# A change to a kernel

A Trainium2 kernel in Tile. Each change is traced through the code before it is run; then its result is given, and at the end why.

## The inputs

From the reference program:

~~~python
D_MODEL = 2048
BATCH = 1
SEQ = 256
DEPTH = 2
HEAD_DIM = 128
ROPE_THETA = 10000.0
BLOCK_Q = 128
EPS = 1e-6
NEG_INF = -1e30
A_HEADS = 8
A_KV_HEADS = 2
IDX_HEADS = 16
IDX_DIM = 128
IDX_TOPK = 256
CONV_CH = 1024
CONV_WIDTH = 31
C_HEADS = 8
N_BRANCH = 3
A_WIDTH = A_HEADS * HEAD_DIM
A_KV_WIDTH = A_KV_HEADS * HEAD_DIM
C_WIDTH = C_HEADS * HEAD_DIM
SPLITS = (A_WIDTH, A_KV_WIDTH, A_KV_WIDTH, A_WIDTH,
          IDX_HEADS * IDX_DIM, IDX_DIM, IDX_HEADS,
          2 * CONV_CH, CONV_CH,
          C_WIDTH, C_WIDTH, C_WIDTH, C_WIDTH,
          N_BRANCH * D_MODEL)
IN_WIDTH = sum(SPLITS)
kernel_name = "hybrid_dsa_conformer_stickbreak_block"
_drawn_inputs = setup_inputs
def setup_inputs(seed: int = 0) -> dict:
    key = jax.random.key(seed)
    ks = jax.random.split(key, 14)
    f32 = jnp.float32
    nrm = lambda k, shape, scale: jax.random.normal(k, shape, f32) * scale
    return {
        "x": nrm(ks[0], (BATCH, SEQ, D_MODEL), 1.0),
        "norm_w": 1.0 + nrm(ks[1], (DEPTH, D_MODEL), 0.02),
        "w_in": nrm(ks[2], (DEPTH, D_MODEL, IN_WIDTH), D_MODEL ** -0.5),
        "conv_w": nrm(ks[3], (DEPTH, CONV_WIDTH, 1, CONV_CH), CONV_WIDTH ** -0.5),
        "conv_b": nrm(ks[4], (DEPTH, CONV_CH), 0.01),
        "conv_ln_w": 1.0 + nrm(ks[5], (DEPTH, CONV_CH), 0.02),
        "conv_ln_b": nrm(ks[6], (DEPTH, CONV_CH), 0.01),
        "w_a_out": nrm(ks[7], (DEPTH, A_WIDTH, D_MODEL), A_WIDTH ** -0.5),
        "w_b_out": nrm(ks[8], (DEPTH, CONV_CH, D_MODEL), CONV_CH ** -0.5),
        "w_c_out": nrm(ks[9], (DEPTH, C_WIDTH, D_MODEL), C_WIDTH ** -0.5),
        "w_out": nrm(ks[10], (DEPTH, D_MODEL, D_MODEL), (2.0 * D_MODEL) ** -0.5),
        "final_norm_w": 1.0 + nrm(ks[11], (D_MODEL,), 0.02),
    }
def setup_inputs(seed=0):
    import zlib
    import numpy as np
    out = dict(_drawn_inputs(seed))
    spreads = {}
    factors = {'norm_w': 4.499, 'conv_b': 8.0, 'conv_ln_w': 8.0, 'conv_ln_b': 8.0, 'final_norm_w': 2.91}
    for name, (base, spread) in spreads.items():
        noise = np.random.default_rng([zlib.crc32(name.encode()), seed]).standard_normal(out[name].shape)
        drawn = base * np.exp(spread * noise) if base else spread * noise
        out[name] = __import__('jax').numpy.asarray(drawn.astype(out[name].dtype))
    for name, factor in factors.items():
        out[name] = (out[name] * factor).astype(out[name].dtype)
    return out
~~~

## The kernel

This version passes the check below. Parts that the changes do not touch are left out, as marked.

~~~python
from contextlib import ExitStack, contextmanager, nullcontext
from functools import partial
import concourse.bass as bass
import concourse.tile as tile
from concourse import mybir
from concourse._compat import with_exitstack
F32 = mybir.dt.float32
F32R = mybir.dt.float32r
AF = mybir.ActivationFunctionType
ALU = mybir.AluOpType
AX = mybir.AxisListType
P = 128
S = 256
NT = S // P
D = 2048
KD = D // P
CW = 1024
KC = CW // P
DEPTH = 2
NH = 8
NIH = 16
TOPK = 64
TAPS = 31
PRE = 2
LATER = 10
URGENT = 10 ** 6
PAD = TAPS - 1
EPS = 1e-6
NEG = -1e30
TAKEN = -3e38
SCALE = float(128 ** -0.5)
WI_SCALE = float(16 ** -0.5 * 128 ** -0.5)
O_QA, O_KA, O_VA, O_ZA = 0, 1024, 1280, 1536
O_QI, O_KI, O_WI = 2560, 4608, 4736
O_UA, O_UG, O_ZB = 4752, 5776, 6800
O_QC, O_KC, O_VC, O_ZC, O_G = 7824, 8848, 9872, 10896, 11920
P_CW, P_CB, P_LW, P_LB, P_END = 0, 248, 256, 264, 272
C_NW, C_ID, C_ONE, C_CB, C_SM, C_UP, C_COS, C_SIN, C_PR = (
    0, 32, 160, 288, 544, 672, 800, 1056, 1312)
C_END = C_PR + DEPTH * P_END
@with_exitstack
def trunk(ctx: ExitStack, tc: tile.TileContext, x, w_in, xt, w_a, w_b, w_c, w_out,
          fnw, consts, out):
    nc = tc.nc
    cp = ctx.enter_context(tc.tile_pool(name="consts", bufs=1))
    wp = ctx.enter_context(tc.tile_pool(name="weights", bufs=1))
    sp = ctx.enter_context(tc.tile_pool(name="slots", bufs=1))
    tp = ctx.enter_context(tc.tile_pool(name="temps", bufs=1))
    dp = ctx.enter_context(tc.tile_pool(name="scratch", bufs=1, space=bass.MemoryType.DRAM))
    ap = ctx.enter_context(tc.tile_pool(name="acc", bufs=2, space=bass.MemoryType.PSUM))
    mp = ctx.enter_context(tc.tile_pool(name="mm", bufs=2, space=bass.MemoryType.PSUM))
    cst = cp.tile([P, C_END], F32, name="cst")
    xin = x.rearrange("(t p) d -> p t d", p=P)
    first = [None]
    def queued():
        return tc.issue_after(first[0].ins) if first[0] is not None else nullcontext()
    x0n = cp.tile([P, C_ID + S], F32, name="x0n")
    idle = tp.tile([P, P], F32, tag="dg", bufs=1, name="idle")
    nc.vector.memset(idle, 0.0)
    eps = cp.tile([P, 1], F32, name="eps")
# ... lines 61 to 64 left out
    upper_r, ones_r = (cp.tile([P, P], F32R, name=n) for n in ("upper_r", "ones_r"))
    def heads(a, n):
        return a.unsqueeze(1).to_broadcast([a.shape[0], n, a.shape[-1]])
    smask2 = heads(cst[:, C_SM:C_SM + P], 2)
# ... lines 69 to 71 left out
    def nm(s):
        uid[0] += 1
        return f"{s}_{uid[0]}"
    def slot(dt=F32):
        return sp.tile([P, KC, S], dt, tag="s8", bufs=12, name=nm("s8"))
    def big():
        return [slot(), slot()]
    def at(b, k):
        return b[k // KC][:, k % KC, :]
    def parts(n, own=()):
        own = list(own)
        return own + [slot(F32R).rearrange("p (k w) t -> p k w t", w=2) for _ in range(n // 4 - len(own))]
    def part(b, i, k, n=1, ts=slice(0, S)):
        return b[k // 4][:, k % 4:k % 4 + n, i, ts]
    def hi(b, k, n=1, ts=slice(0, S)):
        return part(b, 0, k, n, ts)
    def lo(b, k, n=1, ts=slice(0, S)):
        return part(b, 1, k, n, ts)
    def split_at(b, k, n, src, ts=slice(0, S)):
        split(hi(b, k, n, ts), lo(b, k, n, ts), src)
    def mm_tile():
        return mp.tile([P, 1024], F32, tag="mm", name=nm("mm"))
    def acc_tile():
        return ap.tile([P, 2, 512], F32, tag="acc", name=nm("acc"))
    def t4():
        return tp.tile([P, 1024], F32, tag="t4", bufs=4, name=nm("t4"))
    def ev():
        return tp.tile([P, 512], F32, tag="ev", bufs=3, name=nm("ev"))
    def small(w=16, bufs=8):
        return tp.tile([P, w], F32, tag=f"sm{w}", bufs=bufs, name=nm("sm"))
# ... lines 102 to 104 left out
    def advance(e):
        try:
            e[1] = count[0] + next(e[0])
        except StopIteration:
            stages.remove(e)
    pending = []
    @contextmanager
    def behind():
        with tc.high_priority(), tc.issue_after(newest_parts[0].ins), tc.issue_after(newest_parts[1].ins):
            yield
    def step_on(e):
        with behind():
            try:
                e[0] = count[0] + next(e[1])
            except StopIteration:
                pending.remove(e)
    def settle():
        while pending:
            step_on(pending[0])
    def background(mm):
        while pending and pending[0][0] <= count[0]:
            step_on(pending[0])
        for e in stages[:2]:
            if e[1] <= count[0]:
                with tc.issue_after(mm.ins):
                    advance(e)
                break
    def start(gen):
        stages.append([gen, 0])
    def finish():
        while stages:
            advance(stages[0])
    hold = [False]
    def drain(after):
        if hold[0]:
            return
        while waiting and waiting[0][0] <= 0:
            with tc.issue_after(after.ins):
                for f in waiting.pop(0)[1]:
                    f()
            break
        for it in waiting:
            it[0] -= 1
    def flush():
        with tc.issue_after(newest_parts[1].ins):
            while waiting:
                for f in waiting.pop(0)[1]:
                    f()
    newest = [None]
    newest_parts = [None, None]
    def load_unit(w, k0, kn, segs, dst=None):
        n = sum(c for _, c in segs)
        raw = wp.tile([P, kn, n], F32, tag="raw", bufs=4, name=nm("raw"))
        if dst is None:
            dst = (wp.tile([P, kn, n], F32R, tag=t, bufs=3, name=nm(t)) for t in ("wh", "wl"))
# ... lines 160 to 176 left out
    def high(u):
        with tc.high_priority():
            newest_parts[0] = nc.scalar.copy(u[1], u[0])
    def low(u):
        with tc.high_priority():
            newest_parts[1] = sub = nc.vector.tensor_sub(u[2], u[0], u[1].bitcast(F32))
        drain(sub)
    def unit(*args, **kw):
        u = load_unit(*args, **kw)
        high(u)
        low(u)
        return u[1:]
    def mult(o, lhsT, rhs, start, stop):
        newest[0] = nc.tensor.matmul(o, lhsT, rhs, start=start, stop=stop, skip_group_check=True)
        return newest[0]
    def chunk_T(w, c0, n, act, nk):
        acc = acc_tile()
        nf = n // P
# ... lines 195 to 208 left out
    def away(srcs, tmp):
        n = len(srcs)
        tmp = tmp.rearrange("p (t b k i) -> p t b k i", b=4, k=4, i=32)
        z = dp.tile([n, 4, 32, 4, P], F32, tag="z", bufs=4, name=nm("z"))
        with tc.high_priority():
            for t, src in enumerate(srcs):
                nc.vector.transpose(tmp[:, t].rearrange("p b k i -> p k b i"),
                                    src.rearrange("p k (b c) -> p k b c", b=4, c=32))
            for a in range(4):
                nc.gpsimd.dma_start(z[:, :, :, a, :].rearrange("t b c e -> c (t b) e"),
                                    tmp[a * 32:(a + 1) * 32].rearrange("c t b k i -> c (t b) (k i)"))
        return z
    def back(z, y):
        nc.gpsimd.dma_start(y.rearrange("p (t a) k i -> p t (a k i)", a=4), z.rearrange("t b c a e -> (b c) t (a e)"))
    def turned(srcs, use, later=LATER, tmp=None):
        n = len(srcs)
        if tmp is None:
            tmp = tp.tile([P, n * 512], F32, tag="zt", bufs=1, name=nm("zt"))
        z = away([v.rearrange("p (k e) -> p k e", k=4) for v in srcs], tmp)
        def rest():
            y = tp.tile([P, n * 4, 4, 32], F32, tag="zy", bufs=1, name=nm("zy"))
            back(z, y)
            yield later - 2
            yield from use(y)
        pending.append([count[0] + 2, rest()])
    def by_feature(y):
        return y.rearrange("p u k i -> p k u i")
    def blocks(v):
        return v.rearrange("p k (u i) -> p k u i", i=32)
    def chunk_F(w, c0, act, nk, use, later=LATER):
        turned(chunk_N(w, [(c0, 512)], act, nk), use, later)
    def total(acc, dst):
        with tc.high_priority():
            nt = acc.shape[2] // 2
            nc.scalar.copy(dst, acc[:, :, nt:])
            nc.vector.tensor_add(dst, acc[:, :, :nt], dst)
    def summed(acc):
        nf = acc.shape[1]
        v = ev()[:, :nf * acc.shape[2] // 2]
        v3 = v.rearrange("p (f t) -> p f t", f=nf)
        total(acc, v3)
        return v, v3
    def chunk_first(act, units):
# ... lines 252 to 265 left out
        return [acc[:, t, :] for t in range(NT)]
    def token_products(accs, n, w_, act, k0, ku, nk, ts):
        for i, j in ((0, 0), (1, 0), (0, 1)):
            for t, acc in zip(ts, accs):
                for k in range(ku):
                    a = part(act, i, k0 + k, 1, slice(t * P, (t + 1) * P))[:, 0, :]
                    mm = mult(acc[:, :n], a, w_[j][:, k, :], k0 + k == 0 and i == 0 and j == 0,
                              k0 + k == nk - 1 and j == 1)
        return mm
    def token_accs():
        acc = acc_tile()
        return [acc[:, t, :] for t in range(NT)]
    def chunk_N(w, segs, act, nk, ku=2, accs=None, ks=None):
        n = sum(c for _, c in segs)
        if accs is None:
            accs = token_accs()
        for k0 in range(*(ks or (0, nk)), ku):
            background(token_products(accs, n, unit(w, k0, ku, segs), act, k0, ku, nk, range(NT)))
        return accs
    def rsqrt_mean(ssum, n, buf=None):
        w_ = ssum.shape[-1]
        if buf is None:
# ... lines 288 to 297 left out
    def warm_sqrt():
        d = small(1)
        tc.keep_in_program_order(nc.scalar.activation(d, eps, AF.Sqrt))
    def diag_cols(r):
        dg = tp.tile([P, S], F32, tag="dg", bufs=1, name=nm("dg"))
        with tc.high_priority(offset=URGENT):
            for t in range(NT):
                nc.vector.tensor_scalar(dg[:, t * P:(t + 1) * P], ident, r[:, t:t + 1], None, op0=ALU.mult)
        return dg
    def split(h, l, src):
        nc.scalar.copy(h, src)
        nc.vector.tensor_sub(l, src, h.bitcast(F32))
    def pair(n):
        return tuple(tp.tile([P, n], F32R, tag=t, bufs=1, name=nm(t)) for t in ("ph", "pl"))
    def rope_F(dst, y):
        s = t4().rearrange("p (u k i) -> p u k i", k=4, i=32)
        nc.scalar.copy(s[0:64], y[64:128])
        nc.scalar.copy(s[64:128], y[0:64])
        yield 1
        c, d = (v.rearrange("p (u i) -> p u i", i=32).unsqueeze(2).to_broadcast([P, S // 32, 4, 32])
                for v in (cos1, sin1))
        nc.vector.tensor_mul(y, y, c)
        nc.vector.tensor_mul(s, s, d)
        nc.vector.tensor_add(blocks(dst), by_feature(y), by_feature(s))
    def rope(acc, *dsts):
        a, a3 = summed(acc)
        nh, nt = a3.shape[1:]
# ... lines 325 to 341 left out
    def sigmoid_of(y):
        sg = t4().rearrange("p (u k i) -> p u k i", k=4, i=32)
        nc.scalar.activation(sg, y, AF.Sigmoid)
        return sg
    def gate(c0, o, b, w, hx, done=None):
        def use(k, y):
            sg = sigmoid_of(y)
            yield 1
            while done is not None and done.count(k // 4) < NT:
                advance(stages[0])
            nc.vector.tensor_mul(y, y, sg)
            nc.vector.tensor_mul(y, y, blocks(o[:, k:k + 4, :]).rearrange("p k u i -> p u k i"))
            split(blocks(hi(b, k, 4)), blocks(lo(b, k, 4)), by_feature(y))
        for k in range(0, KC, 4):
            chunk_F(w, c0 + k * P, hx, KD, partial(use, k), LATER + 2 if k else LATER - 1)
    def tap(yT, cv, pr, c, q):
        wq = pr[:, P_CW + c * TAPS + q:P_CW + c * TAPS + q + 1]
        o = cv[:, c, :]
        if q == 0:
            nc.vector.tensor_scalar(o, yT[:, c, 0:S], wq, pr[:, P_CB + c:P_CB + c + 1], op0=ALU.mult, op1=ALU.add)
        else:
            nc.vector.scalar_tensor_tensor(o, yT[:, c, q:q + S], wq, o, op0=ALU.mult, op1=ALU.add)
    def x_squares(xc, ssq, q, ts, offset=URGENT):
        n = xc[0].shape[-1]
        sq = ev()
        with tc.high_priority(offset=offset):
            for xt, t in zip(xc, ts):
                nc.scalar.activation(sq[:, :n], xt, AF.Square, accum_out=ssq[:, t, q:q + 1])
    def x_turn(xc, ps=None, k0=0, k1=4):
        if ps is None:
            ps = mm_tile().rearrange("p (k t) -> p k t", t=S)
        for kk in range(k0, k1):
            for i in range(NT):
                nc.tensor.transpose(ps[:, kk, i * P:(i + 1) * P], xc[:, i, kk * P:(kk + 1) * P], ident)
        return ps
    def x_parts(ps, xn, k, nw, n):
        xT, ux = xn
        xs = xT[k // KC][:, k % KC:k % KC + n, :]
        nc.vector.tensor_mul(xs, ps, nw[:, k:k + n].unsqueeze(2).to_broadcast([P, n, S]))
        split_at(ux, k, n, xs)
    def x_parts_F(xn, k, nw, y):
        xT, ux = xn
        xs = xT[k // KC][:, k % KC:k % KC + 4, :]
        nc.vector.tensor_mul(blocks(xs), by_feature(y), nw[:, k:k + 4].unsqueeze(2).unsqueeze(3).to_broadcast([P, 4, S // 32, 32]))
        split_at(ux, k, 4, xs)
        yield 0
    def ssq_total(ssq):
        s = small(2)[:, :ssq.shape[1]]
        with tc.high_priority(offset=URGENT):
            nc.vector.reduce_sum(s, ssq, axis=AX.X)
        return s
    x1 = dp.tile([NT, P, D], F32, name="x1")
    xn = (big(), parts(KD))
    def load_x(k, n=2):
        with tc.high_priority(offset=URGENT), queued():
            first[0] = nc.sync.dma_start(xn[0][k // KC][:, k % KC:k % KC + n, :], xt[:, C_ID + k * S:C_ID + (k + n) * S].rearrange("p (k t) -> p k t", t=S))
# ... lines 398 to 402 left out
    for layer in range(DEPTH):
# ... lines 404 to 407 left out
        hx = parts(KD)
        xT, ux = xn
        rb = tp.tile([P, S], F32, tag="rb", bufs=1, name=nm("rb"))
        seg = [[(O_UG, 512)], [(O_UA, 512)]]
        with tc.manual_schedule(engines={nc.vector.engine}), ExitStack() as order:
            def scale_x(i):
                k = i * 2
                xs = xT[k // KC][:, k % KC:k % KC + 2, :]
                if layer:
                    nc.vector.tensor_mul(xs, xs, heads(rb, 2))
                else:
                    for j in range(2):
                        nc.vector.scalar_tensor_tensor(xs[:, j, :], x_at(k + j), nw[:, k + j:k + j + 1], rb,
                                                       op0=ALU.mult, op1=ALU.mult)
                nc.scalar.copy(hi(hx, k, 2), xs)
            def low_x(i):
                k = i * 2
                xs = xT[k // KC][:, k % KC:k % KC + 2, :]
                nc.vector.tensor_sub(lo(hx, k, 2), xs, hi(hx, k, 2).bitcast(F32))
            def spread(dg):
                rps = mm_tile()
                with tc.high_priority(offset=URGENT), tc.issue_after(newest[0].ins):
                    nc.tensor.matmul(rps[:, :S], ones, dg, start=True, stop=True)
                nc.scalar.copy(rb, rps[:, :S])
            sgs = [ev() for _ in range(2)]
            def follow(k0):
                u = k0 // 2
                if u > 1:
                    scale_x(u - 2)
                if u > 2:
                    low_x(u - 3)
                if u == 4:
                    for t in range(NT):
                        nc.scalar.activation(sgs[t], ga[t], AF.Sigmoid, scale=state["r"][:, t:t + 1])
                root = total_square if layer == 0 else None
                return advance_units(k0)[0], root if u == 0 else (lambda: spread(state["dg"])) if u == 1 else None
            todo = [(k, 2, seg[0]) for k in range(0, KD, 2)] + [(k, 2, seg[1]) for k in range(0, KD, 2)]
            loaded, ready = [], []
            def load(n=1):
                for _ in range(n):
                    if todo:
                        loaded.append(load_unit(w, *todo.pop(0)))
            def convert(n=1):
                for _ in range(n):
                    if loaded:
                        u = loaded.pop(0)
                        high(u)
                        low(u)
                        ready.append(u)
            def advance_units(k0):
                load()
                convert()
                return next_unit(k0), None
            def next_unit(k0):
                _, wh, wl = ready.pop(0)
                return [(k0 + k, (wh[:, k, :], wl[:, k, :])) for k in range(wh.shape[1])]
            state = {}
            def x_at(k):
                return xT[k // KC][:, k % KC, :] if layer or k else x0n[:, C_ID:]
            def x_high(k):
                for j in range(k, k + 2):
                    nc.scalar.activation(hi(ux, j)[:, 0, :], x_at(j), AF.Copy, scale=nw[:, j:j + 1])
            def x_low(k):
                for j in range(k, k + 2):
                    nc.vector.scalar_tensor_tensor(lo(ux, j)[:, 0, :], x_at(j), nw[:, j:j + 1],
                                                   hi(ux, j)[:, 0, :].bitcast(F32), op0=ALU.mult, op1=ALU.subtract)
# ... lines 474 to 491 left out
            def step(k):
                x_high(k)
                high(loaded[0])
                x_low(k)
                low(loaded[0])
                ready.append(loaded.pop(0))
                for q in {4: (0,), 6: (2, 4), 8: (6,), 10: (8,), 12: (10, 12), 14: (14,)}.get(k, ()):
                    x_square(q)
            def total_square():
                ps = mm_tile()
                for t in range(NT):
                    nc.tensor.matmul(ps[:, t:t + 1], state["sum"][:, t * P:(t + 1) * P], ones[:, :1], start=True, stop=True)
                state["r"] = rsqrt_mean(ps[:, :NT], D)
                state["dg"] = diag_cols(state["r"])
# ... lines 506 to 524 left out
                    def between():
                        step(2)
                        load_x(6)
                        load()
# ... lines 529 to 540 left out
            def start_1(k0):
                if k0 == 6:
                    x_parts(x_turn(tail), xn, 12, nw, 4)
                if k0 == 14:
                    state["r"] = rsqrt_mean(ssq_total(ssq), D)
                    state["dg"] = diag_cols(state["r"])
                return advance_units(k0)
# ... lines 548 to 564 left out
        yT = sp.tile([P, KC, S + PAD], F32, tag="yT", bufs=1, name=nm("yT"))
        nc.vector.memset(yT[:, :, 0:PAD], 0.0)
        cv = slot()
        def taps(j, yT=yT, cv=cv, pr=pr):
            ops = []
            for c in range(j * 4, j * 4 + 4, 2):
                for q in range(TAPS):
                    for d in range(2):
                        ops.append(partial(tap, yT, cv, pr, c + d, q))
            while ops:
                n = 1 + (len(waiting) % 3 > 0)
                waiting.append([4, ops[:n]])
                ops = ops[n:]
        def use_u(j, y, yT=yT):
            nc.scalar.copy(blocks(yT[:, j * 4:j * 4 + 4, PAD:]), by_feature(y))
            taps(j)
            yield 0
# ... lines 582 to 596 left out
        qi0 = slot().rearrange("p a b -> p (a b)")
        ks = slot(F32R)
        ki = [ks[:, i:i + 1, :] for i in range(2)]
        hold[0] = True
        def use_i(h, e, y, qi=qi, qi0=qi0):
            nt = S - TOPK
            nc.vector.tensor_add(y[:, 4:6], y[:, 4:6], y[:, 6:8])
# ... lines 604 to 619 left out
        for h in range(0, NIH, 4):
# ... lines 621 to 637 left out
            with tc.high_priority():
                nc.scalar.copy(e, low_)
            turned([acc[:, 0, :], acc[:, 1, :]], partial(use_i, h, e), LATER + 1)
        kiT = sp.tile([P, 1, S], F32, tag="kiT", bufs=1, name=nm("kiT"))
        rope(chunk_T(w, O_KI, P, hx, KD), kiT)
        with tc.high_priority():
            split(*ki, kiT)
        va = [sp.tile([P, NT, 2 * P], F32R, tag=v, bufs=1, name=nm(v)) for v in ("vah", "val")]
        wi = small(NIH, 2)
        wi2 = tp.tile([P, NIH // 2], F32, tag="wi2", bufs=1, name=nm("wi2"))
        a = chunk_N(w, [(O_VA, 256), (O_WI, NIH)], hx, KD)
        for t in range(NT):
            with tc.high_priority():
                split(va[0][:, t, :], va[1][:, t, :], a[t][:, :256])
                ws = a[t][:, 256:256 + NIH]
                if t:
                    nc.scalar.mul(wi, ws, WI_SCALE)
                else:
                    for j in range(2):
                        nc.scalar.mul(wi2[j * TOPK:(j + 1) * TOPK, :],
                                      ws[TOPK:P, :].rearrange("p (i j) -> p i j", j=2)[:, :, j], WI_SCALE)
        kaT = sp.tile([P, 2, S], F32, tag="kaT", bufs=1, name=nm("kaT"))
        rope(chunk_T(w, O_KA, 256, hx, KD), kaT)
        qk = slot(F32R)
        split(qk[:, 0:2, :], qk[:, 2:4, :], kaT)
        bias = {}
        def choose(sc, bs, cb, rows):
            for _ in range(TOPK // 8):
                m8 = small(8)[rows, :]
                nc.vector.max(m8, sc)
                nc.vector.match_replace(sc, m8, sc, TAKEN)
            nc.vector.tensor_scalar(bs, sc, -2e38, NEG, op0=ALU.is_gt, op1=ALU.mult)
            nc.vector.tensor_tensor(bs, bs, cb, op=ALU.min)
        def index_first(qi0=qi0, kiT=kiT, wi2=wi2, bias=bias):
            cb = cst[:, C_CB + P:C_CB + S]
            sc = tp.tile([P, S], F32, tag="sc", bufs=2, name=nm("sc"))[:, :P]
            bs = tp.tile([P, S], F32, tag="bias", bufs=2, name=nm("bias"))
            for g in range(2):
                ps = mm_tile()
                for q in range(4):
                    nc.tensor.matmul(ps[:, q * P:(q + 1) * P], qi0[:, (g * 4 + q) * P:(g * 4 + q + 1) * P], kiT[:, 0, :P],
                                     start=True, stop=True)
                rl = t4()[:, :512]
                nc.scalar.activation(rl, ps[:, :512], AF.Relu)
                for q in range(4):
                    i = g * 4 + q
                    if i == 0:
                        nc.vector.tensor_scalar(sc, rl[:, :P], wi2[:, :1], None, op0=ALU.mult)
                    else:
                        nc.vector.scalar_tensor_tensor(sc, rl[:, q * P:(q + 1) * P], wi2[:, i:i + 1], sc,
                                                       op0=ALU.mult, op1=ALU.add)
                yield 3
            up = slice(TOPK, P)
            nc.scalar.copy(bs[up, :P], sc[:TOPK, :])
            nc.vector.tensor_add(sc[up, :], sc[up, :], bs[up, :P])
            nc.vector.tensor_add(sc[up, :], sc[up, :], cb[up, :])
            choose(sc[up, :], bs[up, :P], cb[up, :], up)
            nc.vector.tensor_copy(bs[:TOPK, :P], cb[:TOPK, :])
            bias[0] = bs
        def index(qi=qi, ki=ki, wi=wi, bias=bias):
            cb = cst[:, C_CB:C_CB + S]
            sc = tp.tile([P, S], F32, tag="sc", bufs=2, name=nm("sc"))
            bs = tp.tile([P, S], F32, tag="bias", bufs=2, name=nm("bias"))
            for g in range(NIH // 4):
                ps = mm_tile()
                for q in range(4):
                    hd = g * 4 + q
                    for n, (i, j) in enumerate(((0, 0), (0, 1), (1, 0))):
                        nc.tensor.matmul(ps[:, q * S:(q + 1) * S], qi[i][:, hd, :], ki[j][:, 0, :],
                                         start=n == 0, stop=n == 2)
                rl = t4()
                nc.scalar.activation(rl, ps, AF.Relu)
                for q in range(4):
                    hd = g * 4 + q
                    nc.vector.scalar_tensor_tensor(sc, rl[:, q * S:(q + 1) * S], wi[:, hd:hd + 1],
                                                   cb if hd == 0 else sc, op0=ALU.mult, op1=ALU.add)
                yield 2
            choose(sc, bs, cb, slice(0, P))
            bias[1] = bs
        settle()
        start(index_first())
        start(index())
        qaT = slot()
        for h in range(0, NH, 4):
            chunk_F(w, O_QA + h * P, hx, KD, partial(rope_F, qaT[:, h:h + 4, :]), LATER - 1)
        hold[0] = False
        qcT = slot()
        def use_q(h, y, qcT=qcT):
            nc.scalar.mul(blocks(qcT[:, h:h + 4, :]), by_feature(y), SCALE)
            yield 0
        chunk_F(w, O_QC, hx, KD, partial(use_q, 0))
        finish()
        attended = []
        def attend(t, c, qaT=qaT, kaT=kaT, qk=qk, va=va, bias=bias, attended=attended):
            n = (t + 1) * P
            ts_ = slice(t * P, (t + 1) * P)
            if t:
                yield 4
                qp = [qk[:, 4 + i * 2:6 + i * 2, :].rearrange("p a (b t) -> p (a b) t", t=P) for i in range(2)]
                with behind():
                    split(*qp, qaT[:, c * 4:c * 4 + 4, ts_])
                yield 2
            ps = mm_tile()
            for q in range(4):
                if t:
                    for m, (i, j) in enumerate(((0, 0), (0, 1), (1, 0))):
                        nc.tensor.matmul(ps[:, q * n:(q + 1) * n], qp[i][:, q, :], qk[:, j * 2 + c, :],
                                         start=m == 0, stop=m == 2)
                else:
                    nc.tensor.matmul(ps[:, q * n:(q + 1) * n], qaT[:, c * 4 + q, ts_], kaT[:, c, :n],
                                     start=True, stop=True)
            lg = t4()
            l3 = lg[:, :4 * n].rearrange("p (h s) -> p h s", h=4)
            nc.vector.scalar_tensor_tensor(l3, ps[:, :4 * n].rearrange("p (h s) -> p h s", h=4), SCALE,
                                           heads(bias[t][:, :n], 4), op0=ALU.mult, op1=ALU.add)
            mx, sm = small(4), small(4)
            nc.vector.tensor_reduce(mx, l3, op=ALU.max, axis=AX.X, negate=True)
            for q in range(4):
                nc.scalar.activation(l3[:, q, :], l3[:, q, :], AF.Exp, bias=mx[:, q:q + 1],
                                     accum_out=sm[:, q:q + 1])
            nc.vector.reciprocal(sm, sm)
            nc.vector.tensor_mul(l3, l3, sm.unsqueeze(2).to_broadcast([P, 4, n]))
            yield 4
            z = away([l3[:, :, s * P:(s + 1) * P] for s in range(t + 1)], t4()[:, :4 * n])
            yield 3
            y = lg[:, :4 * n].rearrange("p (u q i) -> p u q i", q=4, i=32)
            back(z, y)
            yield 7
            ph, pl = pair(1024)
            with behind():
                for s in range(t + 1):
                    split(*(v[:, s * 512:(s + 1) * 512].rearrange("p (q a i) -> p q a i", q=4, a=4) for v in (ph, pl)),
                          by_feature(y[:, s * 4:s * 4 + 4]))
            yield 3
            po = mm_tile()
            for s in range(t + 1):
                for i, (u, v) in enumerate(((va[0], ph), (va[0], pl), (va[1], ph))):
                    nc.tensor.matmul(po[:, :512], u[:, s, c * P:(c + 1) * P], v[:, s * 512:(s + 1) * 512],
                                     start=s == 0 and i == 0, stop=s == t and i == 2)
            nc.scalar.copy(qaT[:, c * 4:c * 4 + 4, ts_], po[:, :512].rearrange("p (h t) -> p h t", h=4))
            attended.append(c)
        for c in range(2):
            for t in range(NT):
                start(attend(t, c))
        chunk_F(w, O_QC + 4 * P, hx, KD, partial(use_q, 4))
        kcT = slot()
        def use_k(h, y, kcT=kcT):
            nc.scalar.copy(blocks(kcT[:, h:h + 4, :]), by_feature(y))
            yield 0
        for h in range(0, NH, 4):
            chunk_F(w, O_KC + h * P, hx, KD, partial(use_k, h))
        ga = parts(KC)
        gate(O_ZA, qaT, ga, w, hx, attended)
        vc = slot()
        vcr = vc.rearrange("p a b -> p (a b)").rearrange("p (t f) -> p t f", t=NT)
        for j in range(2):
            a = chunk_N(w, [(O_VC + j * 512, 512)], hx, KD)
            for t in range(NT):
                with tc.high_priority():
                    nc.scalar.copy(vcr[:, t, j * 512:(j + 1) * 512], a[t])
        finish()
        settle()
        def diag(b):
            return (b[:, :512].rearrange("p (h t) -> p h t", h=2)[:, :, 0:P],
                    b[:, 512:768].rearrange("p (h t) -> p h t", h=2))
        def stick(h0, qcT=qcT, kcT=kcT, vcr=vcr, diag=diag):
            ps = mm_tile()
            for q in range(2):
                nc.tensor.matmul(ps[:, q * S:(q + 1) * S], kcT[:, h0 + q, 0:P], qcT[:, h0 + q, :],
                                 start=True, stop=True)
            for q in range(2):
                nc.tensor.matmul(ps[:, 512 + q * P:512 + (q + 1) * P], kcT[:, h0 + q, P:S],
                                 qcT[:, h0 + q, P:S], start=True, stop=True)
            nk, lb = t4(), t4()
            ab = nc.scalar.activation(nk[:, :768], ps[:, :768], AF.Abs)
            with tc.issue_after(ab.ins):
                nc.scalar.preload_act_table_set("natural_log_exp_and_others")
            nc.scalar.activation(nk[:, :768], nk[:, :768], AF.Exp, scale=-1.0)
            nc.scalar.activation(nk[:, :768], nk[:, :768], AF.Ln, bias=1.0)
            nc.vector.scalar_tensor_tensor(lb[:, :768], ps[:, :768], 0.0, nk[:, :768],
                                           op0=ALU.min, op1=ALU.subtract)
            nc.vector.scalar_tensor_tensor(nk[:, :768], ps[:, :768], 0.0, nk[:, :768],
                                           op0=ALU.max, op1=ALU.add)
            for d in diag(nk):
                nc.vector.tensor_mul(d, d, smask2)
            pr_ = pair(768)
            split(*pr_, nk[:, :768])
            yield 8
            pc = mm_tile()
            for i, v in enumerate(pr_):
                nc.tensor.matmul(pc[:, :512], upper_r, v[:, :512], start=i == 0, stop=False)
            for i, v in enumerate(pr_):
                nc.tensor.matmul(pc[:, :512].rearrange("p (h t) -> p h t", h=2)[:, :, P:S], ones_r,
                                 v[:, 512:768].rearrange("p (h t) -> p h t", h=2), start=False, stop=i == 1)
            for i, v in enumerate(pr_):
                nc.tensor.matmul(pc[:, 512:768], upper_r, v[:, 512:768], start=i == 0, stop=i == 1)
            nc.vector.tensor_sub(lb[:, :768], lb[:, :768], pc[:, :768])
            nc.scalar.activation(lb[:, :768], lb[:, :768], AF.Exp)
            for d in diag(lb):
                nc.vector.tensor_mul(d, d, smask2)
            yield 5
            po = mm_tile()
            for q in range(2):
                vs_ = slice((h0 + q) * P, (h0 + q + 1) * P)
                nc.tensor.matmul(po[:, q * S:(q + 1) * S], vcr[:, 0, vs_], lb[:, q * S:(q + 1) * S],
                                 start=True, stop=False)
                nc.tensor.matmul(po[:, q * S + P:(q + 1) * S], vcr[:, 1, vs_],
                                 lb[:, 512 + q * P:512 + (q + 1) * P], start=False, stop=True)
            nc.scalar.copy(qcT[:, h0:h0 + 2, :], po[:, :512].rearrange("p (h t) -> p h t", h=2))
        for h0 in range(0, NH, 2):
            start(stick(h0))
        def mean_parts(v):
            h, l = pair(S)
            nc.scalar.activation(h, v, AF.Copy, scale=1.0 / CW)
            nc.vector.scalar_tensor_tensor(l, v, 1.0 / CW, h.bitcast(F32), op0=ALU.mult, op1=ALU.subtract)
            return h, l
        def summed_parts(ps, vs):
            for i, v in enumerate(vs):
                nc.tensor.matmul(ps, ones_r, v, start=i == 0, stop=i == 1)
        def conv_norm(cv=cv, pr=pr):
            work = t4()
            red = [work[:, i * S:(i + 1) * S] for i in range(4)]
            sums = red[2:]
            for i in range(2):
                nc.vector.tensor_reduce(red[i], cv[:, i * 4:i * 4 + 4, :].rearrange("p c t -> p t c"), op=ALU.add, axis=AX.X)
            nc.vector.tensor_add(red[0], red[0], red[1])
            vs = mean_parts(red[0])
            yield 3
            ps = mm_tile()
            summed_parts(ps[:, :S], vs)
            for i in range(2):
                cs = cv[:, i * 4:i * 4 + 4, :]
                nc.vector.tensor_sub(cs, cs, heads(ps[:, :S], 4))
                sq = t4()
                nc.scalar.activation(sq.rearrange("p (c t) -> p c t", c=4), cs, AF.Square)
                nc.vector.tensor_reduce(sums[i], sq.rearrange("p (c t) -> p t c", c=4), op=ALU.add, axis=AX.X)
            nc.vector.tensor_add(sums[0], sums[0], sums[1])
            vs = mean_parts(sums[0])
            yield 6
            ps = mm_tile()
            summed_parts(ps[:, :S], vs)
            r = rsqrt_mean(ps[:, :S], 1, t4())
            for i in range(2):
                cs = cv[:, i * 4:i * 4 + 4, :]
                nc.vector.tensor_mul(cs, cs, heads(r, 4))
                sg = t4()
                for c in range(4):
# ... lines 885 to 890 left out
        def use_m(j, y):
            split(blocks(hi(mx, j * 4, 4)), blocks(lo(mx, j * 4, 4)), by_feature(y))
            yield 0
# ... lines 894 to 940 left out
        def residual(c0, n):
            xc = t4()[:, :NT * n].rearrange("p (t d) -> p t d", t=NT)
            if layer == 0:
                nc.sync.dma_start(xc, xin[:, :, c0:c0 + n])
            else:
                nc.sync.dma_start(xc, x1[:, :, c0:c0 + n].rearrange("t p d -> p t d"))
            return xc
# ... lines 948 to 963 left out
        def store_x(xc, c0):
            if not last:
                n = xc.shape[-1]
                nc.scalar.dma_start(x1[:, :, c0:c0 + n].rearrange("t p d -> p t d"), xc)
# ... lines 968 to 1030 left out
def kernel(x, norm_w, w_in, conv_w, conv_b, conv_ln_w, conv_ln_b, w_a_out, w_b_out, w_c_out, w_out,
# ... lines 1032 to 1035 left out
    def col(a, k):
        return np.asarray(a).reshape(DEPTH, k, P).transpose(2, 0, 1)
# ... lines 1038 to 1040 left out
    ins = {
        "x": np.asarray(x).reshape(S, D), "w_in": w_in,
        "xt": np.concatenate([col(norm_w, KD).reshape(P, -1),
                              np.asarray(x).reshape(S, KD, P).transpose(2, 1, 0).reshape(P, -1)], axis=1), "w_a": w_a_out, "w_b": w_b_out, "w_c": w_c_out,
        "w_out": w_out, "fnw": final_norm_w, "consts": _constants(col(norm_w, KD), params),
    }
    nc = _bacc.Bacc("TRN2", target_bir_lowering=False, num_devices=1)
    arrays, args = {}, []
    for name, a in ins.items():
        a = np.ascontiguousarray(a)
        arrays[f"in_{name}_dram"] = a
        args.append(nc.dram_tensor(f"in_{name}_dram", a.shape, mybir.dt.from_np(a.dtype), kind="ExternalInput").ap())
    args.append(nc.dram_tensor("out_0_dram", (S, D), F32, kind="ExternalOutput").ap())
# ... lines 1054 to 1058 left out
~~~

## The check

Each version is built for the chip and then run in the instruction-level simulator with its race detector on. The run must end, and the outputs must be finite and agree with the reference within bounds. A version can fail by a data race, a semaphore race, a deadlock, NaN or inf, wrong values, a read of memory that it has not written, or a refusal by the build. The simulator fills memory that was never written with NaN and refuses most reads of bytes that still belong to an earlier tile. Tile gives a tile its slot at its first write; tiles of one tag take their slots in the order in which the code first writes them, while other ready work may be reordered; a deadlock over slots is found when the kernel is built. The race detector takes semaphore waits and drains, with what follows from them, as order. Queue order serves between TensorE's matmuls and transposes, except in the row-tile case below; on another engine it does not order a compute instruction's write after an earlier compute instruction's read, whatever the distance. It also counts as data races, when nothing orders them, two engines on one PSUM bank and 32-partition quadrant, reads included; two matmuls from different row tiles of one tiling mode into one bank and quadrant; and two Pool instructions in which different Q7 cores both read or both write the same 16 partitions, the cores being counted from each operand's start partition. A wait on an engine's compute instruction covers its earlier compute instructions. Most reads of SBUF or PSUM bytes last written under another tensor's name are refused, padding included.

## Change 1, to the kernel above

~~~diff
--- before.py
+++ after.py
@@ -672,21 +672,19 @@
             cb = cst[:, C_CB + P:C_CB + S]
             sc = tp.tile([P, S], F32, tag="sc", bufs=2, name=nm("sc"))[:, :P]
             bs = tp.tile([P, S], F32, tag="bias", bufs=2, name=nm("bias"))
-            for g in range(2):
-                ps = mm_tile()
-                for q in range(4):
-                    nc.tensor.matmul(ps[:, q * P:(q + 1) * P], qi0[:, (g * 4 + q) * P:(g * 4 + q + 1) * P], kiT[:, 0, :P],
-                                     start=True, stop=True)
-                rl = t4()[:, :512]
-                nc.scalar.activation(rl, ps[:, :512], AF.Relu)
-                for q in range(4):
-                    i = g * 4 + q
-                    if i == 0:
-                        nc.vector.tensor_scalar(sc, rl[:, :P], wi2[:, :1], None, op0=ALU.mult)
-                    else:
-                        nc.vector.scalar_tensor_tensor(sc, rl[:, q * P:(q + 1) * P], wi2[:, i:i + 1], sc,
-                                                       op0=ALU.mult, op1=ALU.add)
-                yield 3
+            ps = mm_tile()
+            for i in range(NIH // 2):
+                nc.tensor.matmul(ps[:, i * P:(i + 1) * P], qi0[:, i * P:(i + 1) * P], kiT[:, 0, :P],
+                                 start=True, stop=True)
+            rl = t4()
+            nc.scalar.activation(rl, ps, AF.Relu)
+            for i in range(NIH // 2):
+                r_ = rl[:, i * P:(i + 1) * P]
+                if i == 0:
+                    nc.vector.tensor_scalar(sc, r_, wi2[:, :1], None, op0=ALU.mult)
+                else:
+                    nc.vector.scalar_tensor_tensor(sc, r_, wi2[:, i:i + 1], sc, op0=ALU.mult, op1=ALU.add)
+            yield 4
             up = slice(TOPK, P)
             nc.scalar.copy(bs[up, :P], sc[:TOPK, :])
             nc.vector.tensor_add(sc[up, :], sc[up, :], bs[up, :P])
@@ -718,8 +716,12 @@
         start(index_first())
         start(index())
         qaT = slot()
+        roped = []
+        def use_a(h, y, qaT=qaT, roped=roped):
+            yield from rope_F(qaT[:, h:h + 4, :], y)
+            roped.append(h)
         for h in range(0, NH, 4):
-            chunk_F(w, O_QA + h * P, hx, KD, partial(rope_F, qaT[:, h:h + 4, :]), LATER - 1)
+            chunk_F(w, O_QA + h * P, hx, KD, partial(use_a, h), LATER - 1)
         hold[0] = False
         qcT = slot()
         def use_q(h, y, qcT=qcT):
@@ -728,57 +730,64 @@
         chunk_F(w, O_QC, hx, KD, partial(use_q, 0))
         finish()
         attended = []
-        def attend(t, c, qaT=qaT, kaT=kaT, qk=qk, va=va, bias=bias, attended=attended):
+        def attend(t, cs, qaT=qaT, roped=roped, kaT=kaT, qk=qk, va=va, bias=bias, attended=attended):
             n = (t + 1) * P
+            nh = 4 * len(cs)
+            blks = [(ci, s) for ci in range(len(cs)) for s in range(t + 1)]
+            while cs[-1] * 4 not in roped:
+                yield 1
             ts_ = slice(t * P, (t + 1) * P)
             if t:
                 yield 4
                 qp = [qk[:, 4 + i * 2:6 + i * 2, :].rearrange("p a (b t) -> p (a b) t", t=P) for i in range(2)]
                 with behind():
-                    split(*qp, qaT[:, c * 4:c * 4 + 4, ts_])
+                    split(*qp, qaT[:, cs[0] * 4:cs[0] * 4 + 4, ts_])
                 yield 2
             ps = mm_tile()
-            for q in range(4):
+            for q in range(nh):
+                c = cs[q // 4]
                 if t:
                     for m, (i, j) in enumerate(((0, 0), (0, 1), (1, 0))):
                         nc.tensor.matmul(ps[:, q * n:(q + 1) * n], qp[i][:, q, :], qk[:, j * 2 + c, :],
                                          start=m == 0, stop=m == 2)
                 else:
-                    nc.tensor.matmul(ps[:, q * n:(q + 1) * n], qaT[:, c * 4 + q, ts_], kaT[:, c, :n],
+                    nc.tensor.matmul(ps[:, q * n:(q + 1) * n], qaT[:, c * 4 + q % 4, ts_], kaT[:, c, :n],
                                      start=True, stop=True)
             lg = t4()
-            l3 = lg[:, :4 * n].rearrange("p (h s) -> p h s", h=4)
-            nc.vector.scalar_tensor_tensor(l3, ps[:, :4 * n].rearrange("p (h s) -> p h s", h=4), SCALE,
-                                           heads(bias[t][:, :n], 4), op0=ALU.mult, op1=ALU.add)
-            mx, sm = small(4), small(4)
+            l3 = lg.rearrange("p (h s) -> p h s", h=nh)
+            nc.vector.scalar_tensor_tensor(l3, ps.rearrange("p (h s) -> p h s", h=nh), SCALE,
+                                           heads(bias[t][:, :n], nh), op0=ALU.mult, op1=ALU.add)
+            mx, sm = small(nh), small(nh)
             nc.vector.tensor_reduce(mx, l3, op=ALU.max, axis=AX.X, negate=True)
-            for q in range(4):
+            for q in range(nh):
                 nc.scalar.activation(l3[:, q, :], l3[:, q, :], AF.Exp, bias=mx[:, q:q + 1],
                                      accum_out=sm[:, q:q + 1])
             nc.vector.reciprocal(sm, sm)
-            nc.vector.tensor_mul(l3, l3, sm.unsqueeze(2).to_broadcast([P, 4, n]))
+            nc.vector.tensor_mul(l3, l3, sm.unsqueeze(2).to_broadcast([P, nh, n]))
             yield 4
-            z = away([l3[:, :, s * P:(s + 1) * P] for s in range(t + 1)], t4()[:, :4 * n])
+            z = away([l3[:, ci * 4:ci * 4 + 4, s * P:(s + 1) * P] for ci, s in blks], t4())
             yield 3
-            y = lg[:, :4 * n].rearrange("p (u q i) -> p u q i", q=4, i=32)
+            y = lg.rearrange("p (u q i) -> p u q i", q=4, i=32)
             back(z, y)
             yield 7
             ph, pl = pair(1024)
             with behind():
-                for s in range(t + 1):
-                    split(*(v[:, s * 512:(s + 1) * 512].rearrange("p (q a i) -> p q a i", q=4, a=4) for v in (ph, pl)),
-                          by_feature(y[:, s * 4:s * 4 + 4]))
+                for b in range(2):
+                    split(*(v[:, b * 512:(b + 1) * 512].rearrange("p (q a i) -> p q a i", q=4, a=4) for v in (ph, pl)),
+                          by_feature(y[:, b * 4:b * 4 + 4]))
             yield 3
             po = mm_tile()
-            for s in range(t + 1):
+            for b, (ci, s) in enumerate(blks):
+                cols = slice(cs[ci] * P, (cs[ci] + 1) * P)
                 for i, (u, v) in enumerate(((va[0], ph), (va[0], pl), (va[1], ph))):
-                    nc.tensor.matmul(po[:, :512], u[:, s, c * P:(c + 1) * P], v[:, s * 512:(s + 1) * 512],
+                    nc.tensor.matmul(po[:, ci * 512:(ci + 1) * 512], u[:, s, cols], v[:, b * 512:(b + 1) * 512],
                                      start=s == 0 and i == 0, stop=s == t and i == 2)
-            nc.scalar.copy(qaT[:, c * 4:c * 4 + 4, ts_], po[:, :512].rearrange("p (h t) -> p h t", h=4))
-            attended.append(c)
-        for c in range(2):
-            for t in range(NT):
-                start(attend(t, c))
+            for ci, c in enumerate(cs):
+                nc.scalar.copy(qaT[:, c * 4:c * 4 + 4, ts_],
+                               po[:, ci * 512:(ci + 1) * 512].rearrange("p (h t) -> p h t", h=4))
+                attended.append(c)
+        for job in ((1, (0,)), (0, (0, 1)), (1, (1,))):
+            start(attend(*job))
         chunk_F(w, O_QC + 4 * P, hx, KD, partial(use_q, 4))
         kcT = slot()
         def use_k(h, y, kcT=kcT):
@@ -801,51 +810,65 @@
             return (b[:, :512].rearrange("p (h t) -> p h t", h=2)[:, :, 0:P],
                     b[:, 512:768].rearrange("p (h t) -> p h t", h=2))
         def stick(h0, qcT=qcT, kcT=kcT, vcr=vcr, diag=diag):
-            ps = mm_tile()
-            for q in range(2):
-                nc.tensor.matmul(ps[:, q * S:(q + 1) * S], kcT[:, h0 + q, 0:P], qcT[:, h0 + q, :],
-                                 start=True, stop=True)
-            for q in range(2):
-                nc.tensor.matmul(ps[:, 512 + q * P:512 + (q + 1) * P], kcT[:, h0 + q, P:S],
-                                 qcT[:, h0 + q, P:S], start=True, stop=True)
-            nk, lb = t4(), t4()
-            ab = nc.scalar.activation(nk[:, :768], ps[:, :768], AF.Abs)
-            with tc.issue_after(ab.ins):
-                nc.scalar.preload_act_table_set("natural_log_exp_and_others")
-            nc.scalar.activation(nk[:, :768], nk[:, :768], AF.Exp, scale=-1.0)
-            nc.scalar.activation(nk[:, :768], nk[:, :768], AF.Ln, bias=1.0)
-            nc.vector.scalar_tensor_tensor(lb[:, :768], ps[:, :768], 0.0, nk[:, :768],
-                                           op0=ALU.min, op1=ALU.subtract)
-            nc.vector.scalar_tensor_tensor(nk[:, :768], ps[:, :768], 0.0, nk[:, :768],
-                                           op0=ALU.max, op1=ALU.add)
-            for d in diag(nk):
-                nc.vector.tensor_mul(d, d, smask2)
+            pss = [mm_tile() for _ in range(2)]
+            for g, ps in enumerate(pss):
+                for q in range(2):
+                    h = h0 + g * 2 + q
+                    nc.tensor.matmul(ps[:, q * S:(q + 1) * S], kcT[:, h, 0:P], qcT[:, h, :], start=True, stop=True)
+                for q in range(2):
+                    h = h0 + g * 2 + q
+                    nc.tensor.matmul(ps[:, 512 + q * P:512 + (q + 1) * P], kcT[:, h, P:S], qcT[:, h, P:S],
+                                     start=True, stop=True)
+            pairs = []
+            for ps in pss:
+                nk, lb = t4(), t4()
+                ab = nc.scalar.activation(nk[:, :768], ps[:, :768], AF.Abs)
+                with tc.issue_after(ab.ins):
+                    nc.scalar.preload_act_table_set("natural_log_exp_and_others")
+                nc.scalar.activation(nk[:, :768], nk[:, :768], AF.Exp, scale=-1.0)
+                nc.scalar.activation(nk[:, :768], nk[:, :768], AF.Ln, bias=1.0)
+                nc.vector.scalar_tensor_tensor(lb[:, :768], ps[:, :768], 0.0, nk[:, :768],
+                                               op0=ALU.min, op1=ALU.subtract)
+                nc.vector.scalar_tensor_tensor(nk[:, :768], ps[:, :768], 0.0, nk[:, :768],
+                                               op0=ALU.max, op1=ALU.add)
+                for d in diag(nk):
+                    nc.vector.tensor_mul(d, d, smask2)
+                pairs.append((nk, lb))
             pr_ = pair(768)
-            split(*pr_, nk[:, :768])
-            yield 8
-            pc = mm_tile()
-            for i, v in enumerate(pr_):
-                nc.tensor.matmul(pc[:, :512], upper_r, v[:, :512], start=i == 0, stop=False)
-            for i, v in enumerate(pr_):
-                nc.tensor.matmul(pc[:, :512].rearrange("p (h t) -> p h t", h=2)[:, :, P:S], ones_r,
-                                 v[:, 512:768].rearrange("p (h t) -> p h t", h=2), start=False, stop=i == 1)
-            for i, v in enumerate(pr_):
-                nc.tensor.matmul(pc[:, 512:768], upper_r, v[:, 512:768], start=i == 0, stop=i == 1)
-            nc.vector.tensor_sub(lb[:, :768], lb[:, :768], pc[:, :768])
-            nc.scalar.activation(lb[:, :768], lb[:, :768], AF.Exp)
-            for d in diag(lb):
-                nc.vector.tensor_mul(d, d, smask2)
+            split(*pr_, pairs[0][0][:, :768])
+            yield 9
+            for nk, lb in pairs:
+                if nk is not pairs[0][0]:
+                    pr_ = pair(768)
+                    split(*pr_, nk[:, :768])
+                    yield 3
+                pc = mm_tile()
+                for i, v in enumerate(pr_):
+                    nc.tensor.matmul(pc[:, :512], upper_r, v[:, :512], start=i == 0, stop=False)
+                for i, v in enumerate(pr_):
+                    nc.tensor.matmul(pc[:, :512].rearrange("p (h t) -> p h t", h=2)[:, :, P:S], ones_r,
+                                     v[:, 512:768].rearrange("p (h t) -> p h t", h=2), start=False, stop=i == 1)
+                for i, v in enumerate(pr_):
+                    nc.tensor.matmul(pc[:, 512:768], upper_r, v[:, 512:768], start=i == 0, stop=i == 1)
+                nc.vector.tensor_sub(lb[:, :768], lb[:, :768], pc[:, :768])
+                nc.scalar.activation(lb[:, :768], lb[:, :768], AF.Exp)
+                for d in diag(lb):
+                    nc.vector.tensor_mul(d, d, smask2)
             yield 5
             po = mm_tile()
-            for q in range(2):
+            for q in range(4):
+                lb, o = pairs[q // 2][1], q % 2
                 vs_ = slice((h0 + q) * P, (h0 + q + 1) * P)
-                nc.tensor.matmul(po[:, q * S:(q + 1) * S], vcr[:, 0, vs_], lb[:, q * S:(q + 1) * S],
+                nc.tensor.matmul(po[:, q * S:(q + 1) * S], vcr[:, 0, vs_], lb[:, o * S:(o + 1) * S],
                                  start=True, stop=False)
                 nc.tensor.matmul(po[:, q * S + P:(q + 1) * S], vcr[:, 1, vs_],
-                                 lb[:, 512 + q * P:512 + (q + 1) * P], start=False, stop=True)
-            nc.scalar.copy(qcT[:, h0:h0 + 2, :], po[:, :512].rearrange("p (h t) -> p h t", h=2))
-        for h0 in range(0, NH, 2):
-            start(stick(h0))
+                                 lb[:, 512 + o * P:512 + (o + 1) * P], start=False, stop=True)
+            nc.scalar.copy(qcT[:, h0:h0 + 4, :], po.rearrange("p (h t) -> p h t", h=4))
+            yield 2
+        def sticks(stick=stick):
+            for h0 in range(0, NH, 4):
+                yield from stick(h0)
+        start(sticks())
         def mean_parts(v):
             h, l = pair(S)
             nc.scalar.activation(h, v, AF.Copy, scale=1.0 / CW)
~~~

### Trace

1. Hunks in order.
   - `index_first`: one `mm` tile of 8×128 columns, one full `t4`, and one yield (4) in place of two (3 each).
   - `use_a`: wraps `rope_F` and appends to `roped`.
   - `attend(t, cs)`: now three jobs. Job (0,(0,1)) handles eight heads. It touches `mm`, `t4`, `sm8`, `ph`/`pl`, `z`, `qk` and `qaT`.
   - `stick`: four heads, two `mm` tiles, four `t4` tiles held in `pairs`, and two successive `pair(768)`. The last copy covers 1024 columns.
   - `sticks()`: one generator in place of four stages.

2. `index_first`. The matmuls write `ps[:, i*P:(i+1)*P]` for i=0, 3, 4 and 7, that is columns 0:128, 384:512, 512:640 and 896:1024. No output crosses column 512, so each stays in one bank. The operand `qi0` has 8·256 = 2048 columns, of which 0:1024 are read, as before. `rl` is 1024 wide and Relu writes all of it before the eight vector reads. `sc` is written at i==0 by `tensor_scalar`. This closes.

3. `attend` shapes. For t=0, n=128 and nh=8 give 1024 columns. For t=1, n=256 and nh=4 also give 1024. `blks` has two entries in both cases: (0,0),(1,0) or (0,0),(0,1). `away` then sees two sources of [P,4,128] and a 1024-wide temporary. `y` is [P,8,4,32], and `b*4:b*4+4` gives 0:4 and 4:8. The shapes close.

4. Does `po` start correctly in the eight-head job? With t=0, `start=s == 0 and i == 0` starts ci=0 in columns 0:512 and ci=1 in 512:1024, which are separate banks. With t=1, ci is 0 and s=0,1 accumulate in one group. The Trainium skill's PSUM page says that a first matmul clears bits over its own bank only, so neither group harms the other. Score groups sharing a bank are each finished before the next start. This closes.

5. Can a job read `qaT` before rope writes it? `while cs[-1] * 4 not in roped: yield 1` blocks on h=4 for jobs 2 and 3, and on h=0 for job 1. `roped.append(h)` follows the last statement of `rope_F`. Writers are therefore traced first, and the tile dependencies carry the rest.

6. Can job order lock `ph`/`pl`? Take job 1 at T: split T+4, scores T+6, away T+10, back T+13, pair T+20, po T+23. Job 2 passes its poll at T+1: away T+5, back T+8, pair T+15, po T+18. Pair order is job 2 then job 1, and `po` order is the same. Two `lg` and two temporaries fill at most four `t4` slots. `attended` gets c=0 from jobs 1 and 2, and c=1 from jobs 2 and 3, so each count reaches NT=2. This closes.

7. `stick` values. The two `ps` tiles take both `mm` slots; their vector reads release them before `pc`. Heads are h0..h0+3. `po` uses 0:512 for q=0,1 and 512:1024 for q=2,3. `lb, o = pairs[q // 2][1], q % 2` picks the right tile and half. Each head's second matmul follows its own start before the next head clears the bank. `qcT` heads h0..h0+3 are read by the score matmuls before the copy. Values close.

8. `t4` inside one `stick`: nk0, lb0, nk1 and lb1 fill four slots, and nothing later in the same call takes a fifth. Both `pr_` use `bufs=1`. The second waits for the `pc` matmuls of the first, which are already traced. Alone, the generator closes.

9. What runs beside it? `for e in stages[:2]` advances the first ready stage. In the old form, stick 1 runs at 0, stick 2 at 1, their `pc` at 8 and 9, and they end at 13 and 14. Sticks 3 and 4 start at 15 and 16 and end at 28 and 29. A stage behind them starts only about 30, with no stick alive. In the new form `sticks()` is one entry, so the next started stage sits in `stages[:2]` during `yield 9`.

10. The next stage generator defined is `conv_norm`. Its `start` call is on a line left out, so its exact position is unknown. Question: what if it follows at once? Let `sticks` run at 0: `pr_` is written and held, and the next trip is at 9. `conv_norm` runs at 1. `work` is the fifth `t4` and takes nk0's slot after the split. `vs = mean_parts(red[0])` takes a new `ph`/`pl`, which must wait for `pr_` to be released. It yields 3.

11. At 4 `conv_norm` traces `ps = mm_tile()` and `summed_parts(ps[:, :S], vs)`. At 9 `sticks` traces `pc = mm_tile()`. Tiles of one tag are first written in code order, so `pc` comes after this `ps`. `ps` waits for `vs`, `vs` waits for `pr_` to be released, and `pr_` is released by the matmuls into `pc`. That is a cycle.

12. Does a later entry avoid it? If `conv_norm`'s first trip falls before the second `stick` and its second trip after that `stick` has begun, `work` stays held through `sums` until `mean_parts(sums[0])`. The new nk, lb, nk, lb need four slots. With `work` they leave no slot for `sq = t4()`, which is traced afterwards and which `work` needs. Some other entry counts do fit, and a start after the last `po` avoids both cycles.

13. Weighing. Indices, banks, shapes and first writers close in every hunk. What remains is the loss of the old separation between sticks and the following stage, with `ph`/`pl` at one buffer, `mm` at two and `t4` at four. The definition of `conv_norm` directly after `start(sticks())` makes overlap likely, and the build would then find a slot cycle. The hidden start line leaves a real chance of a pass. The forecast is a deadlock found at build.

Verdict before the run: it deadlocks (chance of passing: 42 in 100).

### Result

The version passed the check.

## Why change 1 passed

A near version read memory that it had not written, or went out of bounds:

~~~text
RuntimeError: Attempt to read data for sbuf tensor s8_322_1929 (id: 309) accessed memory that's potentially conflicting with
  - s8_2_85 (line 76, id: 13)
~~~

From that version to this one:

~~~diff
--- before.py
+++ after.py
@@ -717,6 +717,10 @@
         start(index())
         qaT = slot()
+        roped = []
+        def use_a(h, y, qaT=qaT, roped=roped):
+            yield from rope_F(qaT[:, h:h + 4, :], y)
+            roped.append(h)
         for h in range(0, NH, 4):
-            chunk_F(w, O_QA + h * P, hx, KD, partial(rope_F, qaT[:, h:h + 4, :]), LATER - 1)
+            chunk_F(w, O_QA + h * P, hx, KD, partial(use_a, h), LATER - 1)
         hold[0] = False
         qcT = slot()
@@ -727,8 +731,10 @@
         finish()
         attended = []
-        def attend(t, cs, qaT=qaT, kaT=kaT, qk=qk, va=va, bias=bias, attended=attended):
+        def attend(t, cs, qaT=qaT, roped=roped, kaT=kaT, qk=qk, va=va, bias=bias, attended=attended):
             n = (t + 1) * P
             nh = 4 * len(cs)
             blks = [(ci, s) for ci in range(len(cs)) for s in range(t + 1)]
+            while cs[-1] * 4 not in roped:
+                yield 1
             ts_ = slice(t * P, (t + 1) * P)
             if t:
@@ -781,7 +787,6 @@
                                po[:, ci * 512:(ci + 1) * 512].rearrange("p (h t) -> p h t", h=4))
                 attended.append(c)
-        start(attend(0, (0, 1)))
-        for c in range(2):
-            start(attend(1, (c,)))
+        for job in ((1, (0,)), (0, (0, 1)), (1, (1,))):
+            start(attend(*job))
         chunk_F(w, O_QC + 4 * P, hx, KD, partial(use_q, 4))
         kcT = slot()
~~~

The easiest break is the eight-head job: it reads `qaT` heads 4 to 7 in `nc.tensor.matmul(..., qaT[:, c * 4 + q % 4, ts_], ...)`. Their writer is the deferred `use_a` for h=4. `chunk_F` queues it in `pending`, first due after 2 units, then after `later - 2` = 7, then after `rope_F`'s `yield 1`. That totals about 10 units, counting one per `background` call. The O_QC chunk after it has only 8, and the `finish()` before the jobs empties `stages`, not `pending`.

`while cs[-1] * 4 not in roped: yield 1` lets the job pass only after `roped.append(h)`, which follows rope's last write; here the new order already puts the job's first trip behind that append. The dependency is then recorded.

The near version had no poll and started `attend(0, (0, 1))` first. Its message refuses a read of `s8_322_1929`, likely `qaT`, over bytes of the earlier `s8_2_85`. Tile orders a read only behind writes already traced. This follows from the code and the message; no skill page decides it. The new order also puts `(1, (0,))` first, which needs only heads 0 to 3. Whether the poll alone would suffice was not run.

On a chip. No chip run of this version is shown, and a pass in the simulator leaves that open.

The trace in hindsight. Step 5 asked the right question and named the right line, but ran no counts. It did not show whether heads 4 to 7 are written at the eight-head job's first trip. Step 1 also lists `qk` among what job (0,(0,1)) touches, but `qk` is used only under `if t`; with t=0 the job reads `qaT` and `kaT`. Nothing later rests on that slip.

The forecast went wrong in steps 10 to 13. The orders drawn in steps 11 and 12 would be slot cycles, but both need `conv_norm` to be alive beside `sticks()`. Step 13 took "The definition of `conv_norm` directly after `start(sticks())`" as making that "likely". A definition starts nothing: only `start(...)` puts a generator in `stages`, and that call is not printed. Step 12 had itself noted that a start after the last `po` avoids both cycles. The printed lines therefore showed a condition, not a fault, and the verdict should not have rested on it. The pass shows that the build found no such cycle; which stage follows, and when, remains unseen.

To carry over. When merged jobs in a generator-scheduled kernel read more of a buffer in one trip, count the units until each deferred writer's last trip and find the line that makes the reader wait for it. Do not infer an overlap of stages from where a generator is defined.
